# Model trunk of pooling, convolution and latent-attention layers on split fp32 matmuls

A Trainium2 kernel in Tile, and a series of changes to it. Each change is traced through the code, then its result is given.

Each layer adds jobs to a `Stream`, one per weight chunk or weight pair. `step()` runs a job's matmuls, calls queued steps at positions 0 to 7, loads two jobs ahead and splits the next job's weights into a high and a low part; steps left over move down by 8 into the next job, ahead of the steps that the job itself added. Inside `manual_schedule`, TensorE, VectorE and ScalarE keep program order, while GpSimd and the DMAs are free; dependencies and slots are tracked per tile. Nearly all activations take one of the 70 slots of tag `u`, held from first write to last read. The eight `xt` tiles must be among them: those slots (147,840 bytes), the `wp` tags (57,344) and `cp` (about 10,100) leave some 14,000 of the 229,376 bytes a partition has by the Trainium skill's page "SBUF — State Buffer", and `xt` needs 16,384.

## The inputs

The reference program's inputs, by name, type and shape:

~~~text
x: float32 [1, 512, 1024]
positions: int32 [1, 512]
pool_norm: float32 [2, 1024]
pool_w_in: float32 [2, 1024, 4096]
pool_w_grp: float32 [2, 4, 512, 512]
pool_scale: float32 [2, 2048]
pool_w_out: float32 [2, 2048, 1024]
conv_norm: float32 [1, 1024]
conv_w_in: float32 [1, 1024, 8192]
conv_w: float32 [1, 3, 2048]
conv_w_out: float32 [1, 2048, 1024]
mla_norm: float32 [1, 1024]
mla_w_in: float32 [1, 1024, 2752]
mla_q_norm: float32 [1, 384]
mla_w_q_up: float32 [1, 384, 3072]
mla_kv_norm: float32 [1, 256]
mla_w_kv_up: float32 [1, 256, 4096]
mla_w_out: float32 [1, 2048, 1024]
final_norm: float32 [1024]
~~~

## The kernel

This version passes the check below. Parts that the changes do not touch are left out, as marked.

~~~python
from contextlib import ExitStack
import numpy as np
import concourse.bass as bass
import concourse.tile as tile
from concourse import mybir
from concourse._compat import with_exitstack
F32 = mybir.dt.float32
F32R = mybir.dt.float32r
I32 = mybir.dt.int32
AF = mybir.ActivationFunctionType
ALU = mybir.AluOpType
PSUM = bass.MemoryType.PSUM
P = 128
S = 512
D = 1024
DI = 2048
KD = D // P
KI = DI // P
NT = S // P
H = 16
DN = 128
DR = 64
QL = 384
KVL = 256
EPS = 1e-6
SCALE = float((DN + DR) ** -0.5)
WINDOWS = (2, 4, 8, 16)
ROPE_BASE = 10000.0
PAD = 16
CH = 1024
HS = S // 2
KK = KD // 2
WARM = 8
ORDERED = {mybir.EngineType.PE, mybir.EngineType.DVE, mybir.EngineType.Activation}
NU = 70
BUFS = {"wr": 4, "wh": 6, "ws": 2, "kept": 1}
VALUES_AT = ((0, 3), (2, 0), (2, 0))
ROTARY_AT = ((2, 1), (1, 1), (1, 1))
SPLIT_Y_FROM = 10
PC = {}
_n = 0
for _name, _w in (
    ("pool_norm0", 8), ("pool_norm1", 8), ("conv_norm", 8), ("mla_norm", 8),
    ("q_norm", 3), ("kv_norm", 2), ("pool_scale0", 16), ("pool_scale1", 16),
    ("conv_w", 48),
):
    PC[_name] = (_n, _w)
    _n += _w
NPAR = _n
C_ID, C_MASK, C_INV, C_FREQ, C_SIGN, NCON = 0, 128, 640, 704, 705, 706
@with_exitstack
def trunk_kernel(ctx: ExitStack, tc: tile.TileContext, a):
    nc = tc.nc
    cp = ctx.enter_context(tc.tile_pool(name="cp", bufs=1))
    wp = ctx.enter_context(tc.tile_pool(name="wp", bufs=1))
    up = ctx.enter_context(tc.tile_pool(name="up", bufs=NU))
    sp = ctx.enter_context(tc.tile_pool(name="sp", bufs=4))
    pp = ctx.enter_context(tc.tile_pool(name="pp", bufs=8, space=PSUM))
    cnt = [0]
    def nm(s):
        cnt[0] += 1
        return f"{s}_{cnt[0]}"
    def ut(s, dt=F32, w=S):
        return up.tile([P, S + PAD], dt, tag="u", name=nm(s))[:, :w]
    def wt(s, tag, dt=F32R, w=CH):
        return wp.tile([P, CH], dt, tag=tag, name=nm(s), bufs=BUFS[tag])[:, :w]
    def halves(t):
        return t.rearrange("p (a b) -> p a b", b=HS)
    def twice(t):
        return t.unsqueeze(1).to_broadcast([P, 2, HS])
    def ps(s):
        return pp.tile([P, S], F32, tag="ps", name=nm(s))
    def f(t):
        return t.bitcast(F32)
    con = cp.tile([P, NCON], F32, name="con")
    par = cp.tile([P, NPAR], F32, name="par")
# ... lines 77 to 79 left out
    act0 = cp.tile([P, 1], F32, name="act0")
    nc.gpsimd.memset(act0, 0.0)
    nc.scalar.activation(act0, act0, AF.Silu)
    ident = con[:, C_ID : C_ID + P]
    maskw = con[:, C_MASK : C_MASK + S]
    ones = cp.tile([P, P], F32R, name="ones")
    nc.gpsimd.memset(f(ones), 1.0)
    mhalf = cp.tile([P, NT], F32, name="mhalf")
    nc.gpsimd.memset(mhalf, -0.5)
    def load_pair(src):
        r, r4, s13 = wt("wr", "wr", F32), wp.tile([P, S], F32, tag="wq", name=nm("wq"), bufs=2), wt("s13", "wr", F32)
        nc.sync.dma_start(r, src[:, :CH])
        nc.sync.dma_start(r4, src[:, CH + S :])
        for q in range(2):
            nc.sync.dma_start(s13[:, q * S : (q + 1) * S], src[:, CH : CH + S])
        nc.gpsimd.dma_start(s13, src[:, :CH], accum_op=ALU.add)
        return r, r4, s13
    raw0 = {}
    def load_x(m):
        nc.sync.dma_start(xt[m], a["xT"][m * P : (m + 1) * P, :])
    def load_w(m, hf):
        raw0[m, hf] = ut("wr")
        nc.sync.dma_start(raw0[m, hf], a["pool_u0"][m][:, hf * S : (hf + 1) * S])
    load_x(0)
# ... lines 104 to 115 left out
    npar = cp.tile([P, 32], F32, name="npar")
    nc.vector.tensor_scalar_mul(npar, par[:, :32], -1.0)
    def pcol(name, i, p=None):
        return (par if p is None else p)[:, PC[name][0] + i : PC[name][0] + i + 1]
    def split(src, s, eng="act", w=S):
        h, l = ut(s + "h", F32R, w), ut(s + "l", F32R, w)
        if eng == "act":
            nc.scalar.activation(h, src, AF.Copy)
        else:
            nc.vector.tensor_copy(h, src)
        nc.vector.tensor_tensor(out=l, in0=src, in1=f(h), op=ALU.subtract)
        return h, l
    class Steps:
        def __init__(self, at=()):
            self.at = dict(at)
        def put(self, at, by=0):
            for pos, fns in at.items():
                self.at.setdefault(pos + by, []).extend(fns)
        def __call__(self, pos):
            while True:
                p = min(self.at, default=1000)
                if p > pos:
                    return
                self.at[p].pop(0)()
                if not self.at[p]:
                    del self.at[p]
    class Stream:
        def __init__(self):
            self.jobs, self.at, self.later, self.raw, self.ready = [], 0, Steps(), {}, {}
        def add(self, kind, src, run):
            self.jobs.append((kind, src, run))
        def load(self, j):
            if j < len(self.jobs) and j not in self.raw:
                kind, src, _ = self.jobs[j]
                self.raw[j] = kind[0](src) if kind else None
        def prepare(self, j):
            if j >= len(self.jobs) or j in self.ready:
                return {}
            kind = self.jobs[j][0]
            self.ready[j], steps = kind[1](self.raw.pop(j)) if kind else (None, {})
            return {p: list(fns) for p, fns in steps.items()}
        def begin(self):
            self.load(0)
            self.load(1)
            first = Steps(self.prepare(0))
            first(7)
            self.later.put(first.at, -8)
        def step(self):
            j = self.at
            self.at += 1
            self.load(j + 1)
            self.load(j + 2)
            now, self.later = self.later, Steps()
            now.put(self.prepare(j + 1))
            self.jobs[j][2](self.ready.pop(j, None), now)
            now(7)
            left, self.later = self.later, Steps()
            self.later.put(now.at, -8)
            self.later.put(left.at)
        def run(self):
            with tc.manual_schedule(engines=ORDERED):
                while self.at < len(self.jobs):
                    self.step()
                self.later(99)
    def load_chunk(src, width=CH):
        raw = wt("wr", "wr", F32, width)
        nc.sync.dma_start(raw, src)
        return raw
    def prepare_chunk(raw, width=CH, pool=False):
        h, l = wt("wh", "wh", w=width), wt("wl", "wh", w=width)
        def high():
            if pool:
                nc.gpsimd.tensor_scalar(out=h, in0=raw, scalar1=1.0, scalar2=1.0, op0=ALU.mult, op1=ALU.mult)
            else:
                nc.scalar.activation(h, raw, AF.Copy)
        def low():
            (nc.gpsimd if pool else nc.vector).tensor_tensor(out=l, in0=raw, in1=f(h), op=ALU.subtract)
        return (h, l), {1: [high], 2: [low]}
    def wchunk(src, width=CH, pool=False):
        w, steps = prepare_chunk(load_chunk(src, width), width, pool)
        Steps(steps)(2)
        return w
    def mm3(out, ah, al, bh, bl, first, last):
        nc.tensor.matmul(out, ah, bh, start=first, stop=False)
        nc.tensor.matmul(out, ah, bl, start=False, stop=False)
        nc.tensor.matmul(out, al, bh, start=False, stop=last)
    def mtile(out, wh, wl, xs, k0=0, kn=KD, ktot=KD, stride=P, off=0):
        for k in range(kn):
            c = slice(k * stride + off, k * stride + off + P)
            mm3(out, wh[:, c], wl[:, c], *xs[k0 + k], first=(k0 + k == 0), last=(k0 + k == ktot - 1))
    class Stats:
        def __init__(self, dim, n):
            self.dim, self.n, self.i, self.sum = dim, n, 0, None
        def add(self, t):
            sq = ut("sq")
            nc.scalar.activation(sq, t, AF.Square)
            self.i += 1
            if self.sum is None:
                self.sum = sq
            else:
                eng = nc.vector if self.i == self.n else nc.gpsimd
                eng.tensor_tensor(out=self.sum, in0=self.sum, in1=sq, op=ALU.add)
        def close(self):
            self.parts = split(self.sum, "ss")
        def rows(self):
            st = ps("st")
            for t in self.parts:
                nc.tensor.matmul(st, ones, t, start=(t is self.parts[0]), stop=(t is self.parts[1]))
            v = sp.tile([P, NT], F32, tag="sv", name=nm("sv"))
            for i in range(NT):
                d = sp.tile([P, P], F32, tag="sd", name=nm("sd"), bufs=2)
# ... lines 227 to 230 left out
            r = sp.tile([P, NT], F32, tag="sr", name=nm("sr"))
            nc.gpsimd.tensor_tensor(out=r, in0=v, in1=mhalf, op=ALU.pow)
            self.r = r
        def diagonal(self):
            r = self.r
            rh = sp.tile([P, NT], F32R, tag="rh", name=nm("rh"))
            nc.vector.tensor_copy(rh, r)
            nc.vector.tensor_tensor(out=r, in0=r, in1=f(rh), op=ALU.subtract)
            self.dg = []
            for t in (f(rh), r):
                dg = ut("dg", F32R)
                for i in range(NT):
                    nc.vector.tensor_scalar_mul(dg[:, i * P : (i + 1) * P], ident, t[:, i : i + 1])
                self.dg.append(dg)
        def bcast(self):
            pr = ps("pr")
            nc.tensor.matmul(pr, ones, self.dg[0], start=True, stop=False)
            nc.tensor.matmul(pr, ones, self.dg[1], start=False, stop=True)
            R = ut("R")
            nc.scalar.activation(R, pr, AF.Copy)
            return R
    class XNorm:
        def __init__(self, gain):
            self.gain, self.xs, self.fm, self.st = gain, [], [], Stats(D, KD)
        def add(self, m, stats=True):
            at = {0: [lambda: self.plain(m)], 2: []}
            if stats:
                at[2].append(lambda: self.st.add(xt[m]))
            if m % 2:
                for pos, fns in self.forms(m // 2).items():
                    at.setdefault(pos, []).extend(fns)
            if stats and m == KD - 1:
                at[2].append(self.st.close)
            return at
        def plain(self, m):
            g = pcol(self.gain, m)
            h, l = ut("xh", F32R), ut("xl", F32R)
            self.xs.append((h, l))
            nc.scalar.activation(h, xt[m], AF.Identity, scale=g)
            nc.vector.scalar_tensor_tensor(out=l, in0=xt[m], scalar=g, in1=f(h), op0=ALU.mult, op1=ALU.subtract)
        def forms(self, kk):
            F, d = {}, {}
# ... lines 273 to 275 left out
            def first():
                d["g"] = ut("g", w=HS)
                nc.scalar.activation(d["g"], xt[e][:, :HS], AF.Identity, scale=ge)
            def sums():
                d1, d2 = d["d"] = ut("d1"), ut("d2")
                stt(out=d1[:, :HS], in0=xt[e][:, HS:], scalar=ge, in1=d["g"], op0=ALU.mult, op1=ALU.subtract)
                stt(out=d1[:, HS:], in0=xt[o][:, :HS], scalar=go, in1=d["g"], op0=ALU.mult, op1=ALU.subtract)
                stt(out=d2[:, :HS], in0=xt[o][:, :HS], scalar=no, in1=d1[:, :HS], op0=ALU.mult, op1=ALU.subtract)
                stt(out=d2[:, HS:], in0=xt[o][:, HS:], scalar=no, in1=d2[:, :HS], op0=ALU.mult, op1=ALU.subtract)
            def high():
                d["h"] = []
                for t, names in zip(d["d"], (("N1", "T3"), ("N2", "T4"))):
                    h, l = ut("fh", F32R), ut("fl", F32R)
                    nc.scalar.activation(h, t, AF.Copy)
                    d["h"].append((h, l))
                    for q, n in enumerate(names):
                        F[n] = h[:, q * HS : (q + 1) * HS], l[:, q * HS : (q + 1) * HS]
                for n, m, q in (("B12", e, 1), ("B21", o, 0), ("B22", o, 1)):
                    F[n] = [t[:, q * HS : (q + 1) * HS] for t in self.xs[m]]
                self.fm.append(F)
            def low():
                for t, (h, l) in zip(d["d"], d["h"]):
                    nc.vector.tensor_tensor(out=l, in0=t, in1=f(h), op=ALU.subtract)
            return {1: [first], 3: [sums], 5: [high], 6: [low]}
    def prepare_pair(raw):
        r, r4, s13 = raw
        ah, al, ch, cl = wt("ah", "wh"), wt("al", "wh"), ut("ch", F32R), ut("cl", F32R)
        sh, sl, th, tl = wt("sh", "wh"), wt("sl", "wh"), wt("th", "ws"), wt("tl", "ws")
        def high(t, h):
            return lambda: nc.scalar.activation(h, t, AF.Copy)
        def low(t, h, l):
            return lambda: nc.vector.tensor_tensor(out=l, in0=t, in1=f(h), op=ALU.subtract)
        def sums():
            nc.vector.tensor_tensor(out=r[:, S:], in0=s13[:, :S], in1=r[:, S:], op=ALU.add)
            nc.vector.tensor_tensor(out=r4, in0=r[:, S:], in1=r4, op=ALU.add)
        def part(h, l, q):
            return [t[:, q * S : (q + 1) * S] for t in (h, l)]
        w = {"A22": part(ah, al, 0), "A11": part(ah, al, 1), "A12": (ch, cl), "S1": part(sh, sl, 0),
             "S3": part(sh, sl, 1), "S2": part(th, tl, 0), "S4": part(th, tl, 1)}
        return w, {4: [high(r, ah)], 5: [low(r, ah, al), high(r4, ch)], 6: [low(r4, ch, cl), sums, high(s13, sh)],
                   7: [low(s13, sh, sl), high(r[:, S:], th[:, :S]), high(r4, th[:, S:])],
                   9: [low(r[:, S:], th[:, :S], tl[:, :S]), low(r4, th[:, S:], tl[:, S:])]}
    PAIR, CHUNK = (load_pair, prepare_pair), (load_chunk, prepare_chunk)
    def product(w, xf, what, form, out, begin=False, end=False, after=None):
        wh, wl = w[what]
        one = None
        for kk in range(KK):
            c = slice(kk * P, (kk + 1) * P)
            xh, xl = xf[kk][form]
            i = nc.tensor.matmul(out, wh[:, c], xh, start=begin and kk == 0, stop=False, skip_group_check=True)
            if one is None:
                one = i.ins
                if after is not None:
                    tc.add_manual_dep(one, after.name, mybir.DependencyInfo(mybir.DependencyClass.NoSync, mybir.DependencyReason.DATA), reason="flags")
            nc.tensor.matmul(out, wh[:, c], xl, start=False, stop=False, skip_group_check=True)
            nc.tensor.matmul(out, wl[:, c], xh, start=False, stop=end and kk == KK - 1, skip_group_check=True)
        return one
    def seven(w, xf, now):
        bx, bv = ps("bx"), ps("bv")
        X, Y, V, Z = bx[:, :HS], bx[:, HS:], bv[:, :HS], bv[:, HS:]
        E, O = ut("E"), ut("O")
        kept = wt("kept", "kept", F32)
        def part(q, n=1):
            return kept[:, q * HS : (q + n) * HS]
        def snap(dst, src):
            nc.scalar.activation(dst, src, AF.Copy)
        now(0)
        p = product(w, xf, "A11", "B12", X, begin=True)
        now(1)
        q = product(w, xf, "S1", "N1", V, begin=True)
        snap(part(0), V)
        now(2)
        product(w, xf, "A22", "T4", Y, after=p)
        snap(part(2, 2), bx)
        now(3)
        product(w, xf, "A12", "B22", Z, after=q)
        now(4)
        product(w, xf, "S2", "N2", X)
        snap(part(1), X)
        now(5)
        product(w, xf, "S4", "B21", V, end=True)
        now(6)
        product(w, xf, "S3", "T3", X, end=True)
        nc.vector.tensor_tensor(out=E, in0=bv, in1=part(1, 2), op=ALU.add)
        nc.vector.tensor_tensor(out=halves(O), in0=twice(X), in1=kept.rearrange("p (a b) -> p a b", b=HS)[:, ::3], op=ALU.add)
        now(7)
        return E, O
    class Layer:
        def __init__(self, xn, at=(1, 3), gap=3):
            self.gap, self.xn, self.R, self.n, self.posts, self.at = gap, xn, None, 0, [], at
        def tile(self, stream, src, post, then=None):
            def run(w, now):
                pt = ps("pt")
                for k in range(KD):
                    now(k)
                    c = slice(k * P, (k + 1) * P)
                    mm3(pt, w[0][:, c], w[1][:, c], *self.xn.xs[k], first=k == 0, last=k == KD - 1)
                self.done(stream, (post, pt, 1))
                if then is not None:
                    then()
            stream.add(CHUNK, src, run)
        def pair(self, stream, src, post, then=None):
            def run(w, now):
                E, O = seven(w, self.xn.fm, now)
                self.done(stream, (post[0], E, 1), (post[1], O, -1))
                if then is not None:
                    then()
            stream.add(PAIR, src, run)
        def done(self, stream, *tiles):
            for t in tiles:
                self.n += 1
                if self.n == self.at[0]:
                    self.xn.st.rows()
                    stream.later.put({3: [self.xn.st.diagonal]})
                if self.n == self.at[1]:
                    self.R = {1: self.xn.st.bcast(), -1: ut("Rn")}
                    nc.scalar.mul(self.R[-1], self.R[1], -1.0)
                self.posts.append(t)
            if self.R is not None:
                for n, (fn, t, sign) in enumerate(self.posts):
                    stream.later.put(fn(t, sign), 0 if len(self.posts) < 3 else n * self.gap)
                self.posts = []
    def half_job(w, ys, m, hf, o, k0, ktot, then=None):
        def run(wl, now):
            pt = o()
            for k in range(8):
                now(k)
                c = slice(k * P, (k + 1) * P)
                mm3(pt, wl[0][:, c], wl[1][:, c], *ys[k0 + k], first=k0 + k == 0, last=k0 + k == ktot - 1)
            if then is not None:
                then(pt)
        return CHUNK, w[m, hf], run
    def out_part(stream, w, ys, hf, xn=None, also=(), scale=None):
        thens = []
        for m in range(KD):
            def then(o, m=m):
                if scale is not None:
                    t = ut("xs")
                    tmul(t, o, scale())
                    o = t
                nc.vector.tensor_tensor(out=xt[m], in0=o, in1=xt[m], op=ALU.add)
                if xn is not None:
                    stream.later.put(xn.add(m))
                if m < len(also):
                    also[m]()
            if m < 2:
                thens.append(then)
            else:
                stream.add(*half_job(w, ys, m, hf, lambda: ps("o"), 0, 8, then))
            if m == 1:
                open_ = []
                def part(wl, now, q):
                    o = ps("o")
                    open_.append((o, wl))
                    for k in range(7):
                        now(k)
                        c = slice(k * P, (k + 1) * P)
                        mm3(o, wl[0][:, c], wl[1][:, c], *ys[k], first=k == 0, last=False)
                    now(7)
                    if q:
                        for (o, (wh, wl)), fn in zip(open_, thens):
                            mm3(o, wh[:, 7 * P :], wl[:, 7 * P :], *ys[7], first=False, last=True)
                            fn(o)
                for q in range(2):
                    stream.add(CHUNK, w[q, hf], lambda wl, now, q=q: part(wl, now, q))
    def out_proj(stream, w, ys, xn):
        for m in range(KD):
            hold = []
            def first(hold=hold):
                hold.append(ps("o"))
                return hold[0]
            def then(o, m=m):
                nc.vector.tensor_tensor(out=xt[m], in0=o, in1=xt[m], op=ALU.add)
                stream.later.put(xn.add(m))
            stream.add(*half_job(w, ys, m, 0, first, 0, KI))
            stream.add(*half_job(w, ys, m, 1, lambda hold=hold: hold[0], 8, KI, then))
    def tmul(dst, src, R):
        nc.vector.tensor_tensor(out=dst, in0=src, in1=R, op=ALU.mult)
    LATE = "u20 u21 m10 u22 u23 m11 h0 z20 z21 u30 u31 m20 u32 u33 m21 z30 z31 m30 m31 h1"
    ORDER = ("u00 u01 u02 u03 u10 u11 z00 z01 m00 u12 u13 m01 z10 z11 " + LATE,
             "u00 u01 u02 u03 z00 z01 u10 u11 m00 u12 u13 m01 z10 z11 " + LATE)
    def pool_layer(stream, j, xn, half, mid=None, at=(1, 3), pre=None):
        wu, wz, wg = a[f"pool_u{j}"], a[f"pool_z{j}"], a[f"pool_grp{j}"]
        ys = [[], []]
        ly = Layer(xn, at, 3 if pre is None else 1)
        u_, z_, m_ = {}, {}, {}
        for g, w in enumerate(WINDOWS):
            pooled, szs = [], []
            def post_u(t, sign, g=g, w=w, pooled=pooled):
                u = up.tile([P, S + PAD], F32, tag="u", name=nm("u"))
                h, l = ut("plh", F32R), ut("pll", F32R)
                pooled.append((h, l))
                sums = []
                def mul():
                    nc.gpsimd.memset(u[:, :PAD], 0.0)
                    tmul(u[:, PAD:], t, ly.R[sign])
                    cur, d = u, 1
                    while d < w:
                        nx = up.tile([P, S + PAD], F32, tag="u", name=nm("s"))
                        lo = 2 * d - 1
                        nc.gpsimd.tensor_tensor(out=nx[:, lo:], in0=cur[:, lo:], in1=cur[:, lo - d : S + PAD - d], op=ALU.add)
                        cur, d = nx, 2 * d
                    sums.append(cur)
                def mean():
                    cur, pd = sums[0], sums[0][:, PAD:]
                    hd = sp.tile([P, PAD], F32, tag="hd", name=nm("hd"))
                    nc.vector.tensor_tensor(out=hd, in0=cur[:, PAD : 2 * PAD], in1=con[:, C_INV + PAD * g : C_INV + PAD * (g + 1)], op=ALU.mult)
                    nc.vector.scalar_tensor_tensor(out=pd, in0=cur[:, PAD:], scalar=1.0 / w, in1=u[:, PAD:], op0=ALU.mult, op1=ALU.subtract)
                    nc.vector.tensor_tensor(out=pd[:, :PAD], in0=hd, in1=u[:, PAD : 2 * PAD], op=ALU.subtract)
                def high():
                    nc.scalar.activation(h, sums[0][:, PAD:], AF.Copy)
                def low():
                    nc.vector.tensor_tensor(out=l, in0=sums[0][:, PAD:], in1=f(h), op=ALU.subtract)
                return {0: [mul], 8: [mean], 11: [high], 13: [low]}
            def post_z(t, sign, szs=szs):
                def scale():
                    tmul(t, t, ly.R[sign])
                def gate():
                    nc.scalar.activation(t, t, AF.Silu)
                    szs.append(t)
                return {0: [scale], 3: [gate]}
            def mix(mm, g=g, pooled=pooled, szs=szs):
                def run(wl, now):
                    for e in range(2):
                        i = 2 * mm + e
                        pm = ps("pm")
                        for k in range(4):
                            now(4 * e + k)
                            c = slice(k * 2 * P + e * P, k * 2 * P + (e + 1) * P)
                            mm3(pm, wl[0][:, c], wl[1][:, c], *pooled[k], first=k == 0, last=k == 3)
                        y, h, l = szs[i], ut("yh", F32R), ut("yl", F32R)
                        ys[g // 2].append((h, l))
                        def gated(pm=pm, y=y, i=i):
                            nc.vector.scalar_tensor_tensor(out=y, in0=pm, scalar=pcol(f"pool_scale{j}", 4 * g + i), in1=y, op0=ALU.mult, op1=ALU.mult)
                        def high(h=h, y=y):
                            nc.scalar.activation(h, y, AF.Copy)
                        def low(h=h, l=l, y=y):
                            nc.vector.tensor_tensor(out=l, in0=y, in1=f(h), op=ALU.subtract)
                        (stream.later if e else now).put({0: [gated], 1: [high], 2: [low]} if e else {5: [gated], 6: [high], 7: [low]})
                stream.add(CHUNK, wg[g, mm], run)
            for i in range(4):
                u_[g, i] = lambda g=g, i=i, post_u=post_u: ly.tile(stream, wu[4 * g + i], post_u)
            for i in range(2):
                z_[g, i] = lambda g=g, i=i, post_z=post_z: ly.pair(stream, wz[2 * g + i], (post_z, post_z), mid and mid(g, i))
                m_[g, i] = lambda mix=mix, i=i: mix(i)
            if g == 0 and pre is not None:
                u_[0, 0] = lambda post_u=post_u: stream.add(None, None, lambda w, now: ly.done(stream, *[(post_u, t, 1) for t in pre()]))
                u_[0, 1] = lambda: None
        for c in ORDER[j].split():
            if c[0] == "h":
                half(int(c[1]), ys[int(c[1])])
            else:
                {"u": u_, "z": z_, "m": m_}[c[0]][int(c[1]), int(c[2])]()
    def conv_layer(stream, xn, half):
        ys = [[], []]
        ly = Layer(xn, gap=6)
        R2 = {}
        for i in range(KI):
            cur = {}
            def post_c(t, sign, i=i, cur=cur):
                cur["c"] = ut("c")
                def mul():
                    s = 1 if i == 0 else -1
                    if s not in R2:
                        R2[s] = ut("R2")
                        nc.vector.tensor_tensor(out=R2[s], in0=ly.R[1], in1=ly.R[s], op=ALU.mult)
                    tmul(cur["c"], t, R2[s])
                return {0: [mul]}
            def post_h(t, sign, i=i, cur=cur):
                ch, cv = up.tile([P, S + PAD], F32, tag="u", name=nm("ch")), ut("cv")
                cur["cv"] = cv
                cw = [pcol("conv_w", 16 * q + i) for q in range(3)]
                def mul():
                    nc.gpsimd.memset(ch[:, :PAD], 0.0)
                    nc.vector.tensor_tensor(out=ch[:, PAD:], in0=t, in1=cur["c"], op=ALU.mult)
                def tap():
                    nc.scalar.activation(cv, ch[:, PAD - 2 : PAD - 2 + S], AF.Identity, scale=cw[0])
                def taps():
                    nc.vector.scalar_tensor_tensor(out=cv, in0=ch[:, PAD - 1 : PAD - 1 + S], scalar=cw[1], in1=cv, op0=ALU.mult, op1=ALU.add)
                    nc.vector.scalar_tensor_tensor(out=cv, in0=ch[:, PAD:], scalar=cw[2], in1=cv, op0=ALU.mult, op1=ALU.add)
                return {0: [mul], 3: [tap], 4: [taps]}
            def post_b(t, sign, i=i, cur=cur):
                return {0: [lambda: nc.vector.tensor_tensor(out=cur["cv"], in0=t, in1=cur["cv"], op=ALU.mult)]}
            def post_z(t, sign, i=i, cur=cur):
                y, h, l, z = cur["cv"], ut("yh", F32R), ut("yl", F32R), ut("z")
                ys[i // 8].append((h, l))
                def out():
                    nc.vector.tensor_tensor(out=y, in0=y, in1=z, op=ALU.mult)
                def high():
                    nc.scalar.activation(h, y, AF.Copy)
                def low():
                    nc.vector.tensor_tensor(out=l, in0=y, in1=f(h), op=ALU.subtract)
                return {0: [lambda: tmul(z, t, ly.R[sign])], 3: [lambda: nc.scalar.activation(z, z, AF.Silu)], 4: [out], 8: [high], 9: [low]}
            if i == 0:
                for q, post in enumerate((post_c, post_h, post_b, post_z)):
                    ly.tile(stream, a["conv_in0"][q], post)
            else:
                ly.pair(stream, a["conv_in"][2 * i - 2], (post_c, post_h))
                ly.pair(stream, a["conv_in"][2 * i - 1], (post_b, post_z))
            if i % 8 == 7:
                half(i // 8, ys[i // 8], lambda: ly.R[1])
    def rope_tables():
        pi = cp.tile([P, S], I32, name="posi")
        nc.sync.dma_start(pi, a["positions"].broadcast_to((P, S)))
        ang, n0, nh, t = ut("ang"), ut("n0"), ut("nh"), ut("t")
        sin, cos = cp.tile([P, S], F32, name="sin"), cp.tile([P, S], F32, name="cos")
        ts = nc.vector.tensor_scalar
        nc.vector.tensor_copy(t, pi)
        ts(out=ang, in0=t, scalar1=con[:, C_FREQ : C_FREQ + 1], scalar2=None, op0=ALU.mult)
        mg = 1.5 * 2.0**23
        ts(out=n0, in0=ang, scalar1=float(1 / (2 * np.pi)), scalar2=mg, op0=ALU.mult, op1=ALU.add)
        ts(out=n0, in0=n0, scalar1=mg, scalar2=None, op0=ALU.subtract)
        mh = mg * 2048.0
        ts(out=nh, in0=n0, scalar1=mh, scalar2=None, op0=ALU.add)
        ts(out=nh, in0=nh, scalar1=mh, scalar2=None, op0=ALU.subtract)
        nc.vector.tensor_tensor(out=n0, in0=n0, in1=nh, op=ALU.subtract)
        c1 = 6.28125
        c2 = float(np.float32(round((2 * np.pi - c1) * 2.0**21) / 2.0**21))
# ... lines 594 to 601 left out
        hp = cp.tile([P, 1], F32, name="hp")
# ... lines 603 to 607 left out
    def mla_layer(stream, xn, begin, cos_sin, nxt):
        ly = Layer(xn)
        lat, szs, kr, ys, seen = [], [], [], [], [0]
        nxt_xn = XNorm("pool_norm1")
        out_proj(nxt, a["mla_out"], ys, nxt_xn)
        skv, sq_ = Stats(KVL, 2), Stats(QL, 3)
        def post_lat(pt, sign):
            n, t = seen[0], ut("lat")
            seen[0] += 1
            lat.append(t)
            st = skv if n < 2 else sq_
            at = {0: [lambda: tmul(t, pt, ly.R[1])], 3: [lambda: st.add(t)]}
            if n in (1, 4):
                at[5] = [st.close]
            return at
        def post_kr(pl, sign):
            kr0, ksw = ut("kr0"), ut("ksw")
            def mul():
                tmul(kr0, pl, ly.R[1])
                for q in range(4):
                    s = q ^ 1
                    nc.sync.dma_start(ksw[32 * q : 32 * q + 32, :], kr0[32 * s : 32 * s + 32, :])
            cos, sin = cos_sin
            def rotate():
                nc.vector.tensor_tensor(out=kr0, in0=kr0, in1=cos, op=ALU.mult)
                nc.vector.scalar_tensor_tensor(out=ksw, in0=ksw, scalar=con[:, C_SIGN : C_SIGN + 1], in1=sin, op0=ALU.mult, op1=ALU.mult)
                nc.vector.tensor_tensor(out=kr0, in0=kr0, in1=ksw, op=ALU.add)
            return {0: [mul], 11: [rotate], 13: [lambda: kr.extend(split(kr0, "kr"))]}
        def post_z(t, sign):
            szs.append(t)
            return {0: [lambda: tmul(t, t, ly.R[sign])], 3: [lambda: nc.scalar.activation(t, t, AF.Silu)]}
        def normed(st, tiles, gain, out):
            Rl = st.bcast()
# ... lines 641 to 643 left out
            def scaled():
                for i, (t, n) in enumerate(zip(tiles, ns)):
                    nc.vector.scalar_tensor_tensor(out=n, in0=t, scalar=pcol(gain, i), in1=Rl, op0=ALU.mult, op1=ALU.mult)
            def high():
                for n, (h, _) in zip(ns, hl):
                    nc.scalar.activation(h, n, AF.Copy)
            def low():
                for n, (h, l) in zip(ns, hl):
                    nc.vector.tensor_tensor(out=l, in0=n, in1=f(h), op=ALU.subtract)
            stream.later.put({2: [scaled], 4: [high], 6: [low]})
        kvl, ql = [], []
        def then(i):
            if i == 0:
                skv.rows()
                stream.later.put({2: [skv.diagonal]})
            elif i == 1:
                sq_.rows()
                stream.later.put({2: [sq_.diagonal]})
            elif i == 2:
                normed(skv, lat[0:2], "kv_norm", kvl)
            elif i == 3:
                normed(sq_, lat[2:5], "q_norm", ql)
        for m in range(5):
            ly.tile(stream, a["mla_in"][m], post_lat)
        ly.tile(stream, a["mla_in"][5], post_kr)
        for i in range(KD):
            ly.pair(stream, a["mla_z"][i], (post_z, post_z), lambda i=i: then(i))
        begin()
        stream.run()
# ... lines 673 to 676 left out
        def values(g):
            wh, wl = wchunk(wv[g], pool=True)
            for tk in range(NT):
                pv = ps("pv")
                for k in range(2):
                    ts_ = slice(tk * P, (tk + 1) * P)
                    xh, xl = kvl[k]
                    c = slice(k * S, (k + 1) * S)
                    nc.tensor.matmul(pv, xh[:, ts_], wh[:, c], start=(k == 0), stop=False)
                    nc.tensor.matmul(pv, xh[:, ts_], wl[:, c], start=False, stop=False)
                    nc.tensor.matmul(pv, xl[:, ts_], wh[:, c], start=False, stop=(k == 1))
                vs[g, tk] = split(pv, "v")
        def qrope(g):
            wh, wl = wchunk(wq[8 + g], 768, pool=True)
            ab = []
            for e in range(2):
# ... lines 693 to 697 left out
            A, B = ab
# ... lines 699 to 712 left out
        def stage_a(h):
            if h % 2 == 0:
                hold["q"] = wchunk(wq[h // 2], 768, pool=True)
            if h % 4 == 0:
                hold["k"] = wchunk(wk[h // 4], pool=True)
            pq = ps("pq")
            mtile(pq, *hold["q"], ql, kn=3, ktot=3, stride=2 * P, off=(h % 2) * P)
            q = split(pq, "q")
            pk = ps("pk")
            mtile(pk, *hold["k"], kvl, kn=2, ktot=2, stride=4 * P, off=(h % 4) * P)
            qk[h] = q, split(pk, "k")
        def scores(h):
# ... lines 725 to 729 left out
            for i in range(NT - 1, -1, -1):
# ... lines 731 to 739 left out
                mx = sp.tile([P, 1], F32, tag="mx", name=nm("mx"))
                sm_ = sp.tile([P, 1], F32, tag="sm", name=nm("sm"))
# ... lines 742 to 764 left out
        def mix(h):
            po = ps("po")
            dv = slice((h % 4) * P, (h % 4 + 1) * P)
            for j, (th, tl) in enumerate(tt.pop(h)):
                lo = j * P
                vh, vl = vs[h // 4, j]
                nc.tensor.matmul(po[:, lo:], vh[:, dv], th, start=(j == 0), stop=False)
                nc.tensor.matmul(po[:, lo:], vh[:, dv], tl, start=False, stop=False)
                nc.tensor.matmul(po[:, lo:], vl[:, dv], th, start=False, stop=(j == NT - 1))
            nc.vector.tensor_tensor(out=szs[h], in0=po, in1=szs[h], op=ALU.mult)
        def split_y(eng=nc.vector):
            h, l = ut("yh", F32R), ut("yl", F32R)
            t = szs[len(ys)]
            nc.scalar.activation(h, t, AF.Copy)
            eng.tensor_tensor(out=l, in0=t, in1=f(h), op=ALU.subtract)
            ys.append((h, l))
# ... lines 781 to 785 left out
            def extra(pos):
                if g < 3:
                    if (e, pos) == VALUES_AT[g]:
                        values(g + 1)
                    if (e, pos) == ROTARY_AT[g]:
                        qrope(g + 1)
# ... lines 792 to 814 left out
    def halves_of(w, gain, also=()):
        nxt = XNorm(gain)
        return nxt, lambda hf, ys, scale=None: out_part(s1, w, ys, hf, nxt if hf else None, () if hf else also, scale)
# ... lines 818 to 820 left out
    def split_w(m, hf, c, copy):
        src, (h, l) = raw0[m, hf][:, c], w0[m, hf]
        copy(h[:, c], src)
        nc.vector.tensor_tensor(out=l[:, c], in0=src, in1=f(h)[:, c], op=ALU.subtract)
# ... lines 825 to 863 left out
    def begin():
        s1.load(1)
        s1.load(2)
        nc.sync.dma_start(con, a["con"])
    xn = mla_layer(s1, xn, begin, cos_sin, s2)
    xtok = {}
    def turn(g):
        for c in range(2):
            pt = ps("xt")
            for q in range(4):
                nc.tensor.transpose(pt[:, q * P : (q + 1) * P], xt[4 * c + q][:, g * P : (g + 1) * P], ident)
            t = ut("xtok")
            nc.scalar.activation(t, pt, AF.Copy)
            xtok[g, c] = t
# ... lines 878 to 894 left out
    def add_tok(i, c, po):
        nc.vector.tensor_tensor(out=xtok[i, c], in0=po, in1=xtok[i, c], op=ALU.add)
    tail = {}
    def last_half(hf, ys):
        if hf == 0:
            for c in range(2):
                token_major(s2, c, 0, ys, add_tok)
        else:
            token_major(s2, 0, 1, ys, finish)
            tail["ys"] = ys
    gf = []
    ssq = sp.tile([P, 2 * NT + 1], F32, tag="ssq", name="ssq", bufs=1)
    def finish(i, c, po):
        t = xtok[i, c]
        nc.vector.tensor_tensor(out=t, in0=po, in1=t, op=ALU.add)
        sq = ut("fsq")
        nc.scalar.activation(sq, t, AF.Square, accum_out=ssq[:, 2 * i + c : 2 * i + c + 1])
        nc.gpsimd.tensor_tensor(out=t, in0=t, in1=gf[c], op=ALU.mult)
    def token_tile(i):
        if i < NT - 1:
            return [(ps("po"), slice(0, S))]
        return [(ps("po")[:, :HS], slice(q * HS, (q + 1) * HS)) for q in range(2)]
    pool_layer(s2, 1, xn, last_half, mid=lambda g, i: (lambda: turn(2 * g + i)) if g < 2 else None)
    def gains():
        for c in range(2):
            gf.append(ut("gf"))
            nc.scalar.dma_start(gf[c], a["final_norm"][:, c * S : (c + 1) * S].broadcast_to((P, S)))
# ... lines 922 to 932 left out
    for i in range(NT):
        b = slice(i * P, (i + 1) * P)
        t = xtok[i, 1]
        v = sp.tile([P, 1], F32, tag="fv", name=nm("fv"))
# ... lines 937 to 947 left out
        r = sp.tile([P, 1], F32, tag="fr", name=nm("fr"))
# ... lines 949 to 958 left out
def _constants():
    con = np.zeros((P, NCON), np.float32)
    con[:, C_ID : C_ID + P] = np.eye(P, dtype=np.float32)
    q, k = np.arange(P)[:, None], np.arange(P)[None, :]
    con[:, C_MASK + S - P : C_MASK + S] = np.where(k <= q, 0.0, -1e30).astype(np.float32)
    t = np.arange(1, PAD + 1, dtype=np.float32)
    for g, w in enumerate(WINDOWS):
        con[:, C_INV + PAD * g : C_INV + PAD * (g + 1)] = np.float32(1.0) / np.minimum(t, np.float32(w))
    freq = (ROPE_BASE ** (-np.arange(0, DR, 2) / DR)).astype(np.float32)
    con[:, C_FREQ] = np.tile(freq, P // 32)
    con[:, C_SIGN] = np.tile(np.repeat(np.array([-1.0, 1.0], np.float32), 32), 2)
    return con
def _layout(i):
    i = {k: np.asarray(v) for k, v in i.items()}
    def cols(v):
        return v.reshape(-1, P).T
    def w_pair(w):
        k, n = w.shape
        t = w.reshape(k // P // 2, 2, P, n // P // 2, 2, P).transpose(3, 4, 1, 2, 0, 5)
        t = np.stack([t[:, 1, 1], t[:, 0, 0], t[:, 1, 0], t[:, 0, 1]], axis=2)
        return t.reshape(n // P // 2, P, 2 * k)
    def w_in(w):
        k, n = w.shape
        return w.reshape(k // P, P, n // P, P).transpose(2, 1, 0, 3).reshape(n // P, P, k)
    def order(w, tiles):
        return np.concatenate([w[:, t * P : (t + 1) * P] for t in tiles], axis=1)
    def w_out(w):
        return w.reshape(2, 8, P, 8, P).transpose(3, 0, 2, 1, 4).reshape(8, 2, P, CH)
# ... lines 987 to 1018 left out
def kernel(**inputs):
# ... lines 1020 to 1023 left out
    aps = {
        k[3:]: nc.dram_tensor(k, v.shape, mybir.dt.from_np(v.dtype), kind="ExternalInput").ap()
        for k, v in arrays.items()
    }
    aps["out"] = nc.dram_tensor("out", (S, D), F32, kind="ExternalOutput").ap()
# ... lines 1029 to 1033 left out
~~~

## The check

Each version is built for the chip and then run in the instruction-level simulator with its race detector on. The run must end, and the outputs must be finite and agree with the reference within bounds. A version can fail by a data race (a PSUM bank conflict among them), a semaphore race, a deadlock, NaN or inf, wrong values, a read of memory that it has not written, or a refusal by the build. The simulator fills memory that was never written with NaN and refuses most reads of bytes that still belong to an earlier tile. Tile gives a tile its slot at its first write; tiles of one tag take their slots in the order in which the code first writes them, while other ready work may be reordered; a deadlock over slots is found when the kernel is built.

## Change 1, to the kernel above

~~~diff
--- before.py
+++ after.py
@@ -312,9 +312,9 @@
             return [t[:, q * S : (q + 1) * S] for t in (h, l)]
         w = {"A22": part(ah, al, 0), "A11": part(ah, al, 1), "A12": (ch, cl), "S1": part(sh, sl, 0),
              "S3": part(sh, sl, 1), "S2": part(th, tl, 0), "S4": part(th, tl, 1)}
-        return w, {4: [high(r, ah)], 5: [low(r, ah, al), high(r4, ch)], 6: [low(r4, ch, cl), sums, high(s13, sh)],
-                   7: [low(s13, sh, sl), high(r[:, S:], th[:, :S]), high(r4, th[:, S:])],
-                   9: [low(r[:, S:], th[:, :S], tl[:, :S]), low(r4, th[:, S:], tl[:, S:])]}
+        return w, {3: [high(r, ah)], 4: [low(r, ah, al), high(r4, ch)], 5: [low(r4, ch, cl), sums, high(s13, sh)],
+                   6: [low(s13, sh, sl)], 7: [high(r[:, S:], th[:, :S]), high(r4, th[:, S:])],
+                   8: [low(r[:, S:], th[:, :S], tl[:, :S]), low(r4, th[:, S:], tl[:, S:])]}
     PAIR, CHUNK = (load_pair, prepare_pair), (load_chunk, prepare_chunk)
     def product(w, xf, what, form, out, begin=False, end=False, after=None):
         wh, wl = w[what]
@@ -354,9 +354,9 @@
         snap(part(1), X)
         now(5)
         product(w, xf, "S4", "B21", V, end=True)
+        nc.vector.tensor_tensor(out=E, in0=bv, in1=part(1, 2), op=ALU.add)
         now(6)
         product(w, xf, "S3", "T3", X, end=True)
-        nc.vector.tensor_tensor(out=E, in0=bv, in1=part(1, 2), op=ALU.add)
         nc.vector.tensor_tensor(out=halves(O), in0=twice(X), in1=kept.rearrange("p (a b) -> p a b", b=HS)[:, ::3], op=ALU.add)
         now(7)
         return E, O
@@ -452,7 +452,7 @@
     def tmul(dst, src, R):
         nc.vector.tensor_tensor(out=dst, in0=src, in1=R, op=ALU.mult)
     LATE = "u20 u21 m10 u22 u23 m11 h0 z20 z21 u30 u31 m20 u32 u33 m21 z30 z31 m30 m31 h1"
-    ORDER = ("u00 u01 u02 u03 u10 u11 z00 z01 m00 u12 u13 m01 z10 z11 " + LATE,
+    ORDER = ("u00 u01 u02 u03 u10 u11 z00 u12 u13 z01 m00 m01 z10 z11 " + LATE,
              "u00 u01 u02 u03 z00 z01 u10 u11 m00 u12 u13 m01 z10 z11 " + LATE)
     def pool_layer(stream, j, xn, half, mid=None, at=(1, 3), pre=None):
         wu, wz, wg = a[f"pool_u{j}"], a[f"pool_z{j}"], a[f"pool_grp{j}"]
@@ -553,7 +553,7 @@
                 def taps():
                     nc.vector.scalar_tensor_tensor(out=cv, in0=ch[:, PAD - 1 : PAD - 1 + S], scalar=cw[1], in1=cv, op0=ALU.mult, op1=ALU.add)
                     nc.vector.scalar_tensor_tensor(out=cv, in0=ch[:, PAD:], scalar=cw[2], in1=cv, op0=ALU.mult, op1=ALU.add)
-                return {0: [mul], 3: [tap], 4: [taps]}
+                return {0: [mul], 2: [tap], 3: [taps]}
             def post_b(t, sign, i=i, cur=cur):
                 return {0: [lambda: nc.vector.tensor_tensor(out=cur["cv"], in0=t, in1=cur["cv"], op=ALU.mult)]}
             def post_z(t, sign, i=i, cur=cur):
@@ -565,7 +565,7 @@
                     nc.scalar.activation(h, y, AF.Copy)
                 def low():
                     nc.vector.tensor_tensor(out=l, in0=y, in1=f(h), op=ALU.subtract)
-                return {0: [lambda: tmul(z, t, ly.R[sign])], 3: [lambda: nc.scalar.activation(z, z, AF.Silu)], 4: [out], 8: [high], 9: [low]}
+                return {0: [lambda: tmul(z, t, ly.R[sign])], 2: [lambda: nc.scalar.activation(z, z, AF.Silu)], 3: [out], 4: [high], 6: [low]}
             if i == 0:
                 for q, post in enumerate((post_c, post_h, post_b, post_z)):
                     ly.tile(stream, a["conv_in0"][q], post)
~~~

The change moves several `prepare_pair`, `post_h` and `post_z` steps earlier, issues the add into `E` before the `S3` product, and places `u12 u13` ahead of `z01 m00` in the first `ORDER`. Two things are to be checked: whether the 70 slots of tag `u` cover the tiles live before `m00`, and whether the first `cur["cv"]` holds every factor when `post_z`'s `high` reads it.

Layer 0 keeps 42 tiles of tag `u`: eight `xt`, sixteen `xh`/`xl`, sixteen `fh`/`fl`, `R` and `Rn`. With `u12 u13` moved up, eight `post_u` calls precede `m00`. A slot goes to a tile at its first write, so each call holds at most three: `u`, `cur` and `nx` in the chain, or the sum, `plh` and `pll` at `low`. `z00` leaves `E` and `O`; `z01` has `ch` and `cl`, read by its `A12` product before its own `E` and `O` are written. Even with every call at its widest, 42 + 24 + 2 + 2 is 70.

In `conv_layer`, `R` arrives with the third tile, so three posts go out at gaps of 6. `tap` at 8 and `taps` at 9 become positions 0 and 1 of the first pair job, and `post_b`'s multiply at 12 becomes position 4. `post_z`, put one job later, has `out` at 3 and `high` at 4 of that same job. `step()` puts `now.at` before `left.at`, so at position 4 the multiply is issued before `high`, which reads a complete `cv`.

Verdict: it passes the check.

Result: the version passed the check.

## Change 2, on top of change 1

~~~diff
--- before.py
+++ after.py
@@ -452,7 +452,7 @@
     def tmul(dst, src, R):
         nc.vector.tensor_tensor(out=dst, in0=src, in1=R, op=ALU.mult)
     LATE = "u20 u21 m10 u22 u23 m11 h0 z20 z21 u30 u31 m20 u32 u33 m21 z30 z31 m30 m31 h1"
-    ORDER = ("u00 u01 u02 u03 u10 u11 z00 u12 u13 z01 m00 m01 z10 z11 " + LATE,
+    ORDER = ("u00 u01 u02 u03 u10 u11 z00 z01 m00 u12 u13 m01 z10 z11 " + LATE,
              "u00 u01 u02 u03 z00 z01 u10 u11 m00 u12 u13 m01 z10 z11 " + LATE)
     def pool_layer(stream, j, xn, half, mid=None, at=(1, 3), pre=None):
         wu, wz, wg = a[f"pool_u{j}"], a[f"pool_z{j}"], a[f"pool_grp{j}"]
@@ -463,6 +463,7 @@
             pooled, szs = [], []
             def post_u(t, sign, g=g, w=w, pooled=pooled):
                 u = up.tile([P, S + PAD], F32, tag="u", name=nm("u"))
+                pd = ut("pd")
                 h, l = ut("plh", F32R), ut("pll", F32R)
                 pooled.append((h, l))
                 sums = []
@@ -477,16 +478,16 @@
                         cur, d = nx, 2 * d
                     sums.append(cur)
                 def mean():
-                    cur, pd = sums[0], sums[0][:, PAD:]
+                    cur = sums[0]
+                    nc.vector.scalar_tensor_tensor(out=pd, in0=cur[:, PAD:], scalar=1.0 / w, in1=u[:, PAD:], op0=ALU.mult, op1=ALU.subtract)
                     hd = sp.tile([P, PAD], F32, tag="hd", name=nm("hd"))
                     nc.vector.tensor_tensor(out=hd, in0=cur[:, PAD : 2 * PAD], in1=con[:, C_INV + PAD * g : C_INV + PAD * (g + 1)], op=ALU.mult)
-                    nc.vector.scalar_tensor_tensor(out=pd, in0=cur[:, PAD:], scalar=1.0 / w, in1=u[:, PAD:], op0=ALU.mult, op1=ALU.subtract)
                     nc.vector.tensor_tensor(out=pd[:, :PAD], in0=hd, in1=u[:, PAD : 2 * PAD], op=ALU.subtract)
                 def high():
-                    nc.scalar.activation(h, sums[0][:, PAD:], AF.Copy)
+                    nc.scalar.activation(h, pd, AF.Copy)
                 def low():
-                    nc.vector.tensor_tensor(out=l, in0=sums[0][:, PAD:], in1=f(h), op=ALU.subtract)
-                return {0: [mul], 8: [mean], 11: [high], 13: [low]}
+                    nc.vector.tensor_tensor(out=l, in0=pd, in1=f(h), op=ALU.subtract)
+                return {0: [mul], 10: [mean], 13: [high], 15: [low]}
             def post_z(t, sign, szs=szs):
                 def scale():
                     tmul(t, t, ly.R[sign])
~~~

The change restores the first `ORDER`, gives each `post_u` a separate `pd` tile for the mean, and moves `mean`, `high` and `low` to positions 10, 13 and 15. Two things are to be checked: whether tag `u` can supply one more slot per `post_u` without a circular wait, and whether each `low` is issued before the `mix` that reads its `pooled` pair.

`pd` takes its slot in `mean`, when the chain has left `u` and one sum; `mean` is their last reader, and `pd` then stands with `plh` and `pll`. At position 2 of `u22`, layer 0 holds 42 lasting tiles (`xt`, `xh`/`xl`, `fh`/`fl`, `R`, `Rn`), 11 of `yh`/`yl`, `z10`'s `O`, `z11`'s `E` and `O`, group 1's pairs (8), `u20`'s pair, and `u21`'s `u` and sum: 68. `pd` is the 69th; `pll` at position 7 reaches 69 again. In `u23`, `u22`'s `u` and first `nx` make 70, and the next `nx` waits on GpSimd, which `ORDERED` omits. `m11`'s `wl`, split at position 2 of `u23`, needs no `u` slot, so `m11` runs and releases eight. No circle forms.

Even if `R` arrives as late as `u11`, the last `u` job before `m00`, gap 1 puts group 0's `low` steps at 15 to 18: position 7 of `z01`, then 0, 1 and 2 of `m00`. `m00` reads `pooled[k]` after `now(k)`, so each pair is written. `u13`'s `low` falls in `z10`, before `m10`; `u33`'s in `z30`, before `m30`.

Verdict: it passes the check.

Result: the version passed the check.

## Change 3, on top of change 1

~~~diff
--- before.py
+++ after.py
@@ -32,8 +32,8 @@
 KK = KD // 2
 WARM = 8
 ORDERED = {mybir.EngineType.PE, mybir.EngineType.DVE, mybir.EngineType.Activation}
-NU = 70
-BUFS = {"wr": 4, "wh": 6, "ws": 2, "kept": 1}
+NU = 68
+BUFS = {"wr": 4, "wh": 6, "s24": 1, "ws": 2, "kept": 1}
 VALUES_AT = ((0, 3), (2, 0), (2, 0))
 ROTARY_AT = ((2, 1), (1, 1), (1, 1))
 SPLIT_Y_FROM = 10
@@ -452,7 +452,7 @@
     def tmul(dst, src, R):
         nc.vector.tensor_tensor(out=dst, in0=src, in1=R, op=ALU.mult)
     LATE = "u20 u21 m10 u22 u23 m11 h0 z20 z21 u30 u31 m20 u32 u33 m21 z30 z31 m30 m31 h1"
-    ORDER = ("u00 u01 u02 u03 u10 u11 z00 u12 u13 z01 m00 m01 z10 z11 " + LATE,
+    ORDER = ("u00 u01 u02 u03 u10 u11 z00 z01 m00 u12 u13 m01 z10 z11 " + LATE,
              "u00 u01 u02 u03 z00 z01 u10 u11 m00 u12 u13 m01 z10 z11 " + LATE)
     def pool_layer(stream, j, xn, half, mid=None, at=(1, 3), pre=None):
         wu, wz, wg = a[f"pool_u{j}"], a[f"pool_z{j}"], a[f"pool_grp{j}"]
~~~

The change lowers `NU` from 70 to 68, adds an `s24` entry to `BUFS`, and puts `z01 m00` back ahead of `u12 u13` in the first `ORDER`. Two things are to be checked: whether 68 slots of tag `u` cover the most tiles live at once in any phase, and whether `m00` and `m01` find their `pooled` and `szs` tiles already written in the restored order.

In layer 0, 42 tiles of tag `u` outlast group 1: eight `xt`, sixteen `xh`/`xl`, sixteen `fh`/`fl`, `R` and `Rn`. `u21`'s `low`, at 13, falls at position 5 of `u22`. By then `m00`, `m01` and `m10` have written six `yh`/`yl` pairs (12); group 1's pooled pairs (8) and `z11`'s `E` and `O` (2) wait for `m11`; `u20` has its pair (2); `u21` holds its last sum and `plh` (2). That is 68, and this `low` must first write `pll`, a 69th.

`low` is itself that sum's last reader. `m11` would release ten, but its `wl` is written at position 2 of `u23`, on VectorE behind this `low`, and `ORDERED` keeps VectorE in program order. The `y` pairs wait for `h0`, after `m11`. The circle is closed: a deadlock at build.

The second place holds. Even if `R` arrives as late as `u11`, gap 1 puts group 0's last `low` at 16, position 0 of `m00`, which reads `pooled[3]` after `now(3)`; `z01`'s `gate` runs in `m00`, before `m01`.

Verdict: it deadlocks.

Result: the version deadlocked.

~~~text
DeadlockException: Deadlock detected!
Tile wq_413_2202 (needed by I-2205, InstDMACopy from kernel.py::92) is waiting for a slot of tag 'wq' of pool 'wp' (bufs=2); all of that tag's slots are held by wq_333_1710, wq_339_1748.
Tile pll_262_1316 (needed by I-1400, InstTensorTensor from kernel.py::488) is waiting for a slot of tag 'u' of pool 'up' (bufs=68); all of that tag's slots are held by E_243_1137, O_244_1138, R_120_501, Rn_121_503, fh_115_474, fh_117_477, fh_55_268, fh_57_271, fh_70_327, fh_72_330, fh_86_387, fh_88_390, fl_116_475, fl_118_478, fl_56_269, fl_58_272, fl_71_328, fl_73_331, fl_87_388, fl_89_391, plh_135_518, plh_138_521, plh_190_887, plh_201_933, plh_251_1273, plh_261_1315, pll_136_519, pll_139_522, pll_191_888, pll_202_934, pll_252_1274, s_270_1332, x_1_72, x_2_73, x_3_74, x_4_75, x_5_76, x_6_77, [cut]
[cut]
~~~

## Change 4, on top of change 2

~~~diff
--- before.py
+++ after.py
@@ -32,8 +32,8 @@
 KK = KD // 2
 WARM = 8
 ORDERED = {mybir.EngineType.PE, mybir.EngineType.DVE, mybir.EngineType.Activation}
-NU = 70
-BUFS = {"wr": 4, "wh": 6, "ws": 2, "kept": 1}
+NU = 68
+BUFS = {"wr": 4, "wh": 6, "s24": 1, "ws": 2, "kept": 1}
 VALUES_AT = ((0, 3), (2, 0), (2, 0))
 ROTARY_AT = ((2, 1), (1, 1), (1, 1))
 SPLIT_Y_FROM = 10
@@ -301,20 +301,20 @@
         r, r4, s13 = raw
         ah, al, ch, cl = wt("ah", "wh"), wt("al", "wh"), ut("ch", F32R), ut("cl", F32R)
         sh, sl, th, tl = wt("sh", "wh"), wt("sl", "wh"), wt("th", "ws"), wt("tl", "ws")
+        s24 = wt("s24", "s24", F32)
         def high(t, h):
             return lambda: nc.scalar.activation(h, t, AF.Copy)
         def low(t, h, l):
             return lambda: nc.vector.tensor_tensor(out=l, in0=t, in1=f(h), op=ALU.subtract)
         def sums():
-            nc.vector.tensor_tensor(out=r[:, S:], in0=s13[:, :S], in1=r[:, S:], op=ALU.add)
-            nc.vector.tensor_tensor(out=r4, in0=r[:, S:], in1=r4, op=ALU.add)
+            nc.vector.tensor_tensor(out=s24[:, :S], in0=s13[:, :S], in1=r[:, S:], op=ALU.add)
+            nc.vector.tensor_tensor(out=s24[:, S:], in0=s24[:, :S], in1=r4, op=ALU.add)
         def part(h, l, q):
             return [t[:, q * S : (q + 1) * S] for t in (h, l)]
         w = {"A22": part(ah, al, 0), "A11": part(ah, al, 1), "A12": (ch, cl), "S1": part(sh, sl, 0),
              "S3": part(sh, sl, 1), "S2": part(th, tl, 0), "S4": part(th, tl, 1)}
         return w, {3: [high(r, ah)], 4: [low(r, ah, al), high(r4, ch)], 5: [low(r4, ch, cl), sums, high(s13, sh)],
-                   6: [low(s13, sh, sl)], 7: [high(r[:, S:], th[:, :S]), high(r4, th[:, S:])],
-                   8: [low(r[:, S:], th[:, :S], tl[:, :S]), low(r4, th[:, S:], tl[:, S:])]}
+                   6: [low(s13, sh, sl)], 7: [high(s24, th)], 8: [low(s24, th, tl)]}
     PAIR, CHUNK = (load_pair, prepare_pair), (load_chunk, prepare_chunk)
     def product(w, xf, what, form, out, begin=False, end=False, after=None):
         wh, wl = w[what]
@@ -452,12 +452,12 @@
     def tmul(dst, src, R):
         nc.vector.tensor_tensor(out=dst, in0=src, in1=R, op=ALU.mult)
     LATE = "u20 u21 m10 u22 u23 m11 h0 z20 z21 u30 u31 m20 u32 u33 m21 z30 z31 m30 m31 h1"
-    ORDER = ("u00 u01 u02 u03 u10 u11 z00 z01 m00 u12 u13 m01 z10 z11 " + LATE,
+    ORDER = ("u00 u01 u02 u03 u10 u11 z00 u12 u13 z01 m00 m01 z10 z11 " + LATE,
              "u00 u01 u02 u03 z00 z01 u10 u11 m00 u12 u13 m01 z10 z11 " + LATE)
     def pool_layer(stream, j, xn, half, mid=None, at=(1, 3), pre=None):
         wu, wz, wg = a[f"pool_u{j}"], a[f"pool_z{j}"], a[f"pool_grp{j}"]
         ys = [[], []]
-        ly = Layer(xn, at, 3 if pre is None else 1)
+        ly = Layer(xn, at)
         u_, z_, m_ = {}, {}, {}
         for g, w in enumerate(WINDOWS):
             pooled, szs = [], []
~~~

The change writes the `prepare_pair` sums to a one-slot `s24` tile, lowers `NU` to 68, moves `u12 u13` ahead of `z01 m00`, and uses the default gap in `pool_layer`. Two things are to be checked: whether `low`'s last read of `s24` is issued before the next pair's `sums` writes it, and whether 68 slots of tag `u` cover the tiles live before `m00`, `pd` included.

`sums` writes `s24` at 5 and `low(s24, th, tl)` reads it at 8, which is position 0 of the pair's own job. The next pair's `sums` comes at position 5 of that job or later, on the same VectorE, so one slot serves.

At the end of `z01`, tag `u` holds 42 lasting tiles (`xt`, `xh`/`xl`, `fh`/`fl`, `R`, `Rn`), two for each of eight `u` tiles, and two `E`/`O` pairs: 62. Before `m00`, 68 slots cover that.

Later they do not. `u21`'s `mean`, at 10, falls at position 2 of `u22`, and as a leftover it precedes `m10`'s second `low` there. Live are the 42, 11 of `yh`/`yl`, `z10`'s `O` (1), `z11`'s `E` and `O` (2), group 1's pairs (8), `u20`'s pair (2), `u21`'s `u` and sum (2): 68. `mean` must first write `pd`, a 69th. It is itself the last reader of `u` and the sum; `O` is released by the `low` behind it; group 1's pairs by `m11`, whose `wl` is split at position 2 of `u23`. All three stand on VectorE in program order, so nothing is released: a deadlock.

Verdict: it deadlocks.

Result: the version deadlocked.

~~~text
DeadlockException: Deadlock detected!
Tile wq_434_2211 (needed by I-2214, InstDMACopy from kernel.py::92) is waiting for a slot of tag 'wq' of pool 'wp' (bufs=2); all of that tag's slots are held by wq_349_1718, wq_355_1756.
Tile wr_323_1516 (needed by I-1517, InstDMACopy from kernel.py::182) is waiting for a slot of tag 'wr' of pool 'wp' (bufs=4); all of that tag's slots are held by wr_277_1323, wr_290_1376, wr_299_1420, wr_310_1463.
[cut]
~~~
